# A change to a kernel

A Trainium2 kernel in raw Bass. Each change is traced through the code before it is run; then its result is given, and at the end why.

## The inputs

From the reference program:

~~~python
D_MODEL = 1024
BATCH = 1
SEQ = 256
DEPTH = 1
HEAD_DIM = 64
FOX_HEADS = 8
DIFF_HEADS = 4
FOX_WIDTH = FOX_HEADS * HEAD_DIM
DIFF_WIDTH = DIFF_HEADS * 2 * HEAD_DIM
MIX_WIDTH = FOX_WIDTH + DIFF_WIDTH
IN_WIDTH = 3 * FOX_WIDTH + FOX_HEADS + 3 * DIFF_WIDTH
D_FF = ((8 * D_MODEL // 3 + 255) // 256) * 256
BLOCK_Q = 128
EPS = 1e-6
PLE_DIM = 256
SGU_CHUNK = 128
SGU_GROUPS = 8
SGU_WIDTH = D_MODEL
SGU_GROUP_DIM = SGU_WIDTH // SGU_GROUPS
ATT_HEADS = 16
ATT_WIDTH = ATT_HEADS * HEAD_DIM
MOBA_BLOCK = 256
MOBA_TOPK = 3
Q_CHUNK = 64
REL_BUCKETS = 32
REL_MAX_DIST = 1024
D_FF_2 = 4 * D_MODEL
SPLITS = (SGU_WIDTH, SGU_WIDTH, ATT_WIDTH, ATT_WIDTH, ATT_WIDTH, D_MODEL, D_MODEL)
IN_COLS = sum(SPLITS)
_gather_blocks = jax.vmap(jax.vmap(lambda blocks, idx: blocks[idx]))
_drawn_inputs = setup_inputs
def setup_inputs(seed=0):
    out = dict(first_inputs(seed))
    for name, value in second_inputs(seed + 1).items():
        if name != "x":
            out[name + "_2"] = value
    return out
def setup_inputs(seed=0):
    import zlib
    import numpy as np
    out = dict(_drawn_inputs(seed))
    spreads = {}
    factors = {'ln1_g': 8.0,
     'ln2_g': 8.0,
     'b_f': 8.0,
     'fox_qk_g': 8.0,
     'diff_qk_g': 8.0,
     'diff_lam': 3.128,
     'diff_norm_g': 25.732,
     'ln_v_g_2': 41.912,
     'ln_v_b_2': 64.0,
     'norm_ple_g_2': 200.0,
     'norm_mix_g_2': 8.0,
     'b_sgu_spatial_2': 8.0,
     'rel_bias_2': 27.093,
     'norm_ffn_g_2': 8.0,
     'p_2': 8.0,
     'w_ple_gate_2': 8.0,
     'w_ple_proj_2': 8.0}
    for name, (base, spread) in spreads.items():
        noise = np.random.default_rng([zlib.crc32(name.encode()), seed]).standard_normal(out[name].shape)
        drawn = base * np.exp(spread * noise) if base else spread * noise
        out[name] = __import__('jax').numpy.asarray(drawn.astype(out[name].dtype))
    for name, factor in factors.items():
        out[name] = (out[name] * factor).astype(out[name].dtype)
    return out
~~~

## The kernel

This version passes the check below. Parts that the changes do not touch are left out, as marked.

~~~python
from contextlib import ExitStack
from math import exp as _exp
import numpy as np
import concourse.bass as bass
from concourse import mybir
F32 = mybir.dt.float32
F32R = mybir.dt.float32r
ALU = mybir.AluOpType
ACT = mybir.ActivationFunctionType
AX = mybir.AxisListType.X
P = 128
D = 1024
S = 256
TB = S // P
KC = D // P
HD = 64
FOX, DIFF, MOBA = 8, 4, 16
GATE = HD + FOX
W = 512
DFF = 2816
DFF2 = 4096
EPS = 1e-6
MASKED = -1e30
BUCKETS = 32
LAM_INIT = 0.8 - 0.6 * _exp(0.0)
SKEW = 384
RAW, SPL = 5, 3
STAGE = 19820
C_ID, C_MASK, C_ALIBI, C_HOT = 0, 128, 384, 1408
C_ALL = C_HOT + SKEW
V_LN1, V_B1, V_LN2, V_MIX, V_FFN, V_PLE, V_BS, V_QK, V_DN = 0, 8, 24, 32, 40, 48, 56, 64, 68
V_ALL = 69
V_EARLY = V_LN2
V_C = V_ALL + 3
PAIRS = FOX // 2 + DIFF + MOBA // 2
FOX_P, DIFF_P = FOX // 2, DIFF
BETWEEN = {"fox": (2, 1, 1, 2, 2), 1: (2, 1, 1, 2, 1), 2: (2, 1, 1, 1, 1), 3: (2, 0, 1, 1, 1),
           "diff": (2, 0, 1, 0, 1), 7: (1, 0, 1, 0, 1),
           "moba": (2, 0, 1, 0, 1), 8: (2, 0, 1, 0, 0), 15: (2, 1, 1, 0, 1)}
def kind_of(u):
    return "fox" if u < FOX_P else "diff" if u < FOX_P + DIFF_P else "moba"
def plan():
    tiles, slabs, order = [], [], []
    def tile(name, n, chunks, operand, width=W):
        tiles.append(dict(name=name, n=n, K=chunks, operand=operand, width=width))
        return len(tiles) - 1
    def slab(T, weight, col, k0, chunks=4, width=W):
        s = len(slabs)
        slabs.append(dict(weight=weight, row=k0 * P, chunks=chunks, col=col, cols=width))
        return [("piece", dict(T=T, k=k0 + j, slab=s, off=j * width, first=j == 0, last=j == chunks - 1))
                for j in range(chunks)]
    def whole(name, n, weight, col, operand, width=W):
        T = tile(name, n, KC, operand, width)
        return slab(T, weight, col, 0, 4, width) + slab(T, weight, col, 4, 4, width) + [("evac", T)]
    def long(name, n, weight, operand, chunks):
        T = tile(name, n, chunks, operand)
        out = []
        for k0 in range(0, chunks, 4):
            out += slab(T, weight, n * W, k0, min(4, chunks - k0))
        return out + [("evac", T)]
    def halves(name, weight, col, operand, ahead, between, after=()):
        Ts = [tile(name, n, KC, operand) for n in range(2)]
        out = slab(Ts[0], weight, col, 0) + ahead + slab(Ts[1], weight, col + W, 0) + between
        for n, T in enumerate(Ts):
            out += slab(T, weight, col + n * W, 4) + [("evac", T)] + (after[n] if after else [])
        return out
    def insert(items, *at):
        out = list(items)
        for pos, steps in sorted(at, reverse=True, key=lambda x: x[0]):
            out[pos:pos] = steps
        return out
    def attention(us, filler, late=()):
        filler = list(filler)
        def fill(n):
            out = []
            while n > 0 and filler:
                it = filler.pop(0)
                out.append(it)
                n -= it[0] in ("piece", "ada")
            while filler and filler[0][0] not in ("piece", "ada"):
                out.append(filler.pop(0))
            return out
# ... lines 83 to 105 left out
    def turns(kind, n, pairs):
        return [("turn", (kind, n, h)) for h in pairs]
    def parts(kind, n, pairs):
        return [("part", (kind, n, h)) for h in pairs]
    ada = [("ada", j) for j in range(3 * KC)]
    fox = [tile("fox", n, KC, "h") for n in range(2)]
    def column(j):
        return [("col", j), ("part0", j)]
    def rows(j):
        return [("chunk", j), ("rows", j)]
    early = [("split", None)]
# ... lines 117 to 123 left out
            order += {KC - 4: [("setup", 0)], KC - 3: early + [("relbias", 0)]}.get(j, [])
        elif j == KC - 2:
            order += [pair[0], *early, ("vectors", 0)]
            second = pair[1]
        else:
            order += [pair[0], ("evac", fox[0]), second, pair[1], ("evac", fox[1])]
    order += early + [("fgate", 0), ("unit", 0), ("logf", 0), ("unit", 1)]
    now = whole("fox", 2, "w_in", 2 * W, "h")
    order += insert(now, (4, early), (6, [("heads", 0)]))
    tail = []
    for n in range(3):
        tail += whole("diff", n, "w_in", 3 * W + FOX + n * W, "h")
    tail = insert(tail, (11, [("unit", 2)]), (20, [("unit", 3)]), (23, ada[8:10]))
    wo = [tile("w_out", n, KC, "mix") for n in range(2)]
# ... lines 138 to 149 left out
        width = min(W, DFF - n * W)
# ... lines 151 to 200 left out
            held = tiles[it[1]["T"]]["name"] == "w_out" and it[1]["k"] == 4 and tiles[it[1]["T"]]["n"] == 1
# ... lines 202 to 212 left out
TILES, SLABS, ORDER, TURNS = plan()
assert [p["slab"] for kind, p in ORDER if kind == "piece" and p["first"]] == list(range(len(SLABS)))
LAST_SLAB = {p["T"]: p["slab"] for kind, p in ORDER if kind == "piece"}
STREAM = [it for it in ORDER if it[0] in ("split", "ada", "chunk")]
STREAM_AT = {it: n for n, it in enumerate(STREAM)}
def transfers(it):
    return 2 if it[0] == "chunk" else 1
def spread(ap, n):
    return bass.AP(tensor=ap.tensor, offset=ap.offset, ap=[list(d) for d in ap.ap] + [[0, n]])
def backwards(ap):
    d = [list(x) for x in ap.ap]
    step, n = d[-1]
    return bass.AP(tensor=ap.tensor, offset=ap.offset + step * (n - 1), ap=d[:-1] + [[-step, n]])
def twice(ap):
    d = [list(d) for d in ap.ap]
    return bass.AP(tensor=ap.tensor, offset=ap.offset, ap=[d[0], [0, TB], d[1]])
def slabs_before(step, operand):
    n = 0
    for it in ORDER:
        if it == step:
            return n
        if it[0] == "piece" and it[1]["last"] and TILES[it[1]["T"]]["operand"] == operand:
            n = it[1]["slab"] + 1
    raise ValueError(step)
def turned_head(u, i):
    k = kind_of(u)
    if k == "fox":
        return 2 * u + i
    if k == "diff":
        return FOX + u - FOX_P
    return FOX + DIFF + 2 * (u - FOX_P - DIFF_P) + i
def pair_of_turned(j):
    if j < FOX:
        return j // 2
    if j < FOX + DIFF:
        return FOX_P + j - FOX
    return FOX_P + DIFF_P + (j - FOX - DIFF) // 2
def build(nc, A, out):
    ctx = ExitStack()
    with ctx:
        def sem(name):
            return ctx.enter_context(nc.semaphore(name))
        def sb(name, shape, dt=F32, where=None):
            return (where or ctx).enter_context(nc.sbuf_tensor(name, shape, dt))
        PS = ctx.enter_context(nc.psum_tensor("PS", [P, 8, W], F32))
        skew = nc.dram_tensor("skew_dram", [MOBA, SKEW], F32, kind="Internal")
        g_dram = nc.dram_tensor("g_dram", [2, D], F32, kind="Internal")
        whi = sb("whi", [P, SPL, 4 * W], F32R)
        wlo = sb("wlo", [P, SPL, 4 * W], F32R)
# ... lines 262 to 270 left out
        AB = sb("AB", [P, 4, KC], F32, g)
# ... lines 272 to 295 left out
        _ = sb("setup_space", [P, 1472], F32, gg)
# ... lines 297 to 299 left out
        _ = sb("relrow_space", [P, 1024], F32, gg)
# ... lines 301 to 335 left out
        pp = sb("pp", [P, TB, D], F32, g)
        gfin = sb("gfin", [P, D], F32, g)
        fin = sb("fin", [P, TB, D], F32, g)
        thp = sb("thp", [P, 2, TB, W], F32, g)
        g.close()
        _ = sb("stage_space", [P, STAGE])
# ... lines 342 to 353 left out
        expo = sb("expo", [P, 16])
# ... lines 355 to 358 left out
        nss = sb("nss", [P, 6, TB, 2])
        nrs = sb("nrs", [P, 6, TB])
        nrs2 = sb("nrs2", [P, 6, TB])
# ... lines 362 to 368 left out
        rows_done = sem("rows_done")
        ada_used = sem("ada_used")
        gemm_done = sem("gemm_done")
# ... lines 372 to 412 left out
        sums_made = sem("sums_made")
        norm_rs = sem("norm_rs")
# ... lines 415 to 458 left out
        x_done = sem("x_done")
# ... lines 460 to 464 left out
        ple_th = sem("ple_th")
# ... lines 466 to 484 left out
        p_ps = sem("p_ps")
        p_hi = sem("p_hi")
        p_lo = sem("p_lo")
        pp_in = sem("pp_in")
        gfin_in = sem("gfin_in")
        out_made = sem("out_made")
        out_done = sem("out_done")
        act_step = sem("act_step")
        dve_step = sem("dve_step")
        pool_step = sem("pool_step")
        def slab_view(t, slot, s):
            m = SLABS[s]
            return t[:, slot, 0:m["chunks"] * m["cols"]]
        def home(s):
            return (s // 2 % SPL, s % 2) if s < KC else ((s - KC // 2) % SPL, 0)
        def split_view(t, s):
            slot, half = home(s)
            return t[:, slot, half * 2 * W:half * 2 * W + SLABS[s]["chunks"] * SLABS[s]["cols"]]
        def slabs_under(s):
            slot, half = home(s)
            under = [e for e in range(s) if home(e)[0] == slot and (e >= KC or s >= KC or home(e)[1] == half)]
            return under[-1] + 1 if under else 0
        def landed(eng, it):
            n = STREAM_AT[it]
            eng.wait_ge(raw_in[n % RAW], 16 * sum(transfers(STREAM[m]) for m in range(n % RAW, n + 1, RAW)))
            return n % RAW
        def bank0(T):
            return 2 * (T % 2)
        def tile_ps(T):
            return PS[:, bank0(T):bank0(T) + TB, 0:TILES[T]["width"]]
        def complete(eng, T):
            if T == 0:
                eng.wait_ge(first_done, 1)
            else:
                eng.wait_ge(gemm_done, LAST_SLAB[T] + 1)
        def by_rows(T):
            return TILES[T]["name"] in ("w_out", "ple") and TILES[T]["n"] == 1
        def rows_complete(eng, T, t):
            if by_rows(T) and t == 0:
                eng.wait_ge(rows_done, 1 if TILES[T]["name"] == "w_out" else 2)
            else:
                complete(eng, T)
        def tile_readers(T):
            name, n = TILES[T]["name"], TILES[T]["n"]
            if name in ("fox", "diff"):
                j = n + (0 if name == "fox" else 3)
                return [(tok_in, j + 1)] + ([(sq_in, n + 1 + (0 if name == "fox" else 2))] if n < 2 else [])
            if name in ("q", "k", "vatt"):
                return [(tok2_in, 2 * ("q", "k", "vatt").index(name) + n + 1)]
            if name in ("w_out2", "ff2"):
                return [(x_done, 2 * ((4 if name == "w_out2" else 6) + n + 1))]
            if name in ("w_out", "down"):
                return [(scaled, 2 * ((0 if name == "w_out" else 2) + n + 1))]
            s, before = {"gate": (r_in, 0), "up": (hid_in, 0), "v": (v_in, 0), "u": (u_in, 0), "ga": (ga_th, 0),
                         "gb": (gb_in, 0), "ff1": (relu_in, 0), "ple_proj": (pp_in, 0), "ple": (ple_th, 0)}[name]
            return [(s, before + n + 1)]
        def turn_bank(q):
            return 4 + (q % 4 if q >= 2 else q % 2)
        def chunk_bank(j):
            return 6 + j % 2
        def row_of(j):
            return mod[:, 0, j % 2 * 256:(j % 2 + 1) * 256]
# ... lines 547 to 560 left out
        def is_affine(key):
            return key[0] == "norm" and key[1] == 1
        def affine(key):
            h = 2 * (key[2] % 2)
            return affb[:, h:h + 2, :]
        def gain_of(key, c):
            kind, n, h = key
            if kind == "norm" and n >= 2:
                v = (V_MIX, V_FFN, V_PLE)[n - 2] + 2 * h + c
                return col[:, v:v + 1]
            if kind == "diff":
                return col[:, V_ALL + 2:V_ALL + 3]
            return 0.5 if kind == "merge" else None
        def heads_of(u):
            k = kind_of(u)
            if k == "moba":
                c = (u - FOX_P - DIFF_P) * P
                return tok2[:, 0, :, c:c + P], tok2[:, 1, :, c:c + P], 0.125, 1.0, (tok2_in, 4)
            j = 0 if k == "fox" else 3
            c = (u if k == "fox" else u - FOX_P) * P
            gq, gk = (V_ALL, V_QK + 1) if k == "fox" else (V_ALL + 1, V_QK + 3)
            return (tok1[:, j, :, c:c + P], tok1[:, j + 1, :, c:c + P],
                    col[:, gq:gq + 1], col[:, gk:gk + 1], (qk_ready, 2 if k == "fox" else 4))
        def scores_sb(u):
            return (sc2 if kind_of(u) == "moba" else sc1)[:, u % 2]
        def probs_T(u):
            return pt2 if kind_of(u) == "moba" else pt1
        def heads_bank(u):
            return 7 if kind_of(u) == "moba" else 4
        def probs_bank(u, n):
            return (4, 6)[n] if kind_of(u) == "moba" else 6
        def squares_of(n, t, h):
            if n in (3, 4):
                return mod[:, t, :]
            return (None, xnb, xnb, None, None, fin)[n][:, t, h * W:(h + 1) * W]
        NSETUP = 6
        NROWS = 10
        QB = ((0, P), (P, 3 * P))
        block = ctx.enter_context(nc.Block())
        @block.sync
        def _(sp):
            for n, it in enumerate(STREAM):
                if it == ("chunk", 0):
                    sp.dma_start(x[:, :, :], A["x"][0].rearrange("(t p) d -> p t d", p=P)).then_inc(x_in, 16)
                elif it == ("split", 4):
                    for name, v in (("ln2_g", V_LN2), ("norm_mix_g_2", V_MIX), ("norm_ffn_g_2", V_FFN),
                                    ("norm_ple_g_2", V_PLE)):
                        sp.dma_start(vec[v:v + KC, :], A[name].rearrange("a (r q) -> (a r) q", q=P)).then_inc(vec_in, 16)
                    sp.dma_start(vec[V_BS:V_BS + KC, :], A["b_sgu_spatial_2"][0]).then_inc(vec_in, 16)
                elif it == ("split", 3):
                    for name, r in (("fox_qk_g", V_QK), ("diff_qk_g", V_QK + 2)):
                        for h in range(2):
                            sp.dma_start(vec[r:r + 2, h * HD:(h + 1) * HD], A[name][0]).then_inc(vec_in, 16)
                    sp.dma_start(vec[V_DN:V_DN + 1, :], A["diff_norm_g"]).then_inc(vec_in, 16)
                elif it == ("split", 2):
                    for r in (0, HD):
                        sp.dma_start(wfg[:, :, r:r + FOX], A["w_in"][0, :, 3 * W:3 * W + FOX].rearrange("(c p) h -> p c h", p=P)
                                     ).then_inc(gate_w_in, 16)
                if n >= RAW:
                    kind, i = STREAM[n - RAW]
                    if kind == "ada":
                        sp.wait_ge(ada_used, i - KC + 1)
                    elif kind == "chunk":
                        sp.wait_ge(rows_ps, i + 1)
                    else:
                        sp.wait_ge(lo_made, i + 1)
                if it[0] == "chunk":
                    dst = raw[:, n % RAW, :].rearrange("p (k a c) -> p k a c", k=KC, a=2)
                    for a in range(2):
                        c = a * D + it[1] * P
                        sp.dma_start(dst[:, :, a, :], A["w_ada"][0, :, c:c + P].rearrange("(k p) c -> p k c", p=P)
                                     ).then_inc(raw_in[n % RAW], 16)
                    continue
                if it[0] == "ada":
                    pack, k = divmod(it[1], KC)
                    w, dst = A["w_ada"], raw[:, n % RAW, :]
                    src = w[0, k * P:(k + 1) * P, pack * 4 * W:(pack + 1) * 4 * W]
                else:
                    m = SLABS[it[1]]
                    src = A[m["weight"]][0, m["row"]:m["row"] + m["chunks"] * P,
                                         m["col"]:m["col"] + m["cols"]].rearrange("(c p) n -> p c n", p=P)
                    dst = slab_view(raw, n % RAW, it[1]).rearrange("p (c n) -> p c n", c=m["chunks"])
                sp.dma_start(dst, src).then_inc(raw_in[n % RAW], 16)
            for n in range(2 * TB):
                t, h = divmod(n, 2)
                sp.wait_ge(out_made, n + 1)
                sp.dma_start(out[0, t * P:(t + 1) * P, h * W:(h + 1) * W], fin[:, t, h * W:(h + 1) * W]
                             ).then_inc(out_done, 16)
            sp.wait_ge(out_done, 16 * 2 * TB)
        @block.tensor
        def _(pe):
            reader = {}
            def take(*banks):
                for b in banks:
                    for s, v in reader.pop(b, ()):
                        pe.wait_ge(s, v)
            def products(out_ap, pairs):
                for n, (a, b) in enumerate(pairs):
                    last = pe.matmul(out_ap, a, b, start=(n == 0), stop=(n == len(pairs) - 1))
                return last
            def operand_ready(T, k):
                name = TILES[T]["operand"]
                if name == "mix":
                    if k < 4:
                        pe.wait_ge(mix_lo, k + 1)
                    else:
                        pe.wait_ge(turn_lo, TURNS[("diff", 0, (k - 4) // 2)] + 1)
                elif TILES[T]["name"] in ("fox", "diff"):
                    pe.wait_ge(part_lo, k + 1)
                elif name == "p":
                    pe.wait_ge(p_lo, 1)
                elif name == "hid":
                    kind = "hid" if TILES[T]["K"] == DFF // P else "hid2"
                    pe.wait_ge(turn_lo, TURNS[(kind, k // 4, k % 4 // 2)] + 1)
                else:
                    tn = TILES[T]["name"]
                    key = {"gate": ("norm", 1), "up": ("norm", 1),
                           "w_out2": ("merge",), "ff1": ("norm", 3), "ple": ("norm", 4)}.get(tn, ("norm", 2))
                    key = ("merge", k // 4, k % 4 // 2) if key == ("merge",) else (*key, k // 2)
                    pe.wait_ge(turn_lo, TURNS[key] + 1)
            def operand(T, k, t):
                name = TILES[T]["operand"]
                big = hidT1 if TILES[T]["K"] == DFF // P else hidT2
                src = {"h": hT, "mix": mixT, "p": pT, "hid": big}[name]
                return src[:, 0, k, t * P:(t + 1) * P], src[:, 1, k, t * P:(t + 1) * P]
            for it in ORDER:
                kind, i = it
                if kind == "piece":
# ... lines 689 to 691 left out
                        pe.wait_ge(hi_made, s + 1)
                        pe.wait_ge(lo_made, s + 1)
                    if k == 0 and T >= 2:
                        for ready in tile_readers(T - 2):
                            pe.wait_ge(*ready)
                    operand_ready(T, k)
                    def product(k, off, t):
                        wh = split_view(whi, s)[:, off:off + width]
                        wl = split_view(wlo, s)[:, off:off + width]
                        ah, al = operand(T, k, t)
                        o = PS[:, bank0(T) + t, 0:width]
                        end = k == TILES[T]["K"] - 1
                        pe.matmul(o, ah, wh, start=(k == 0), stop=False)
                        pe.matmul(o, ah, wl, start=False, stop=False)
                        return pe.matmul(o, al, wh, start=False, stop=end)
                    if s == LAST_SLAB[T] and by_rows(T):
                        if not i["first"]:
                            continue
                        for k2 in range(k + 1, k + 4):
                            operand_ready(T, k2)
                        for t in range(TB):
                            for j in range(4):
                                last = product(k + j, off + j * width, t)
                            if t == 0:
                                last.then_inc(rows_done, 1)
                        last.then_inc(gemm_done, 1)
                        continue
                    for t in range(TB):
                        last = product(k, off, t)
                    if i["last"]:
                        last.then_inc(gemm_done, 1)
                    elif (T, k) == (0, KC - 1):
                        last.then_inc(first_done, 1)
                elif kind == "cond":
                    pe.wait_ge(cond_in, 32)
# ... lines 727 to 940 left out
        def _(act):
# ... lines 942 to 945 left out
            act.dma_start(vec[V_B1:V_B1 + 2 * KC, :], A["b_ada"][:, 0:2 * D].rearrange("a (r q) -> (a r) q", q=P)
                          ).then_inc(early_in, 16)
            def squares(n, h):
                if n == 1:
                    act.wait_ge(rel_out, 16)
                if n in (3, 4):
                    act.wait_ge(sums_made, 4 * (n - 1) + 2 * h)
                for t in range(TB):
                    act.wait_ge(x_done, 2 * (2 * n - 2 + h) + t + 1)
                    act.activation(squares_of(n, t, h), x[:, t, h * W:(h + 1) * W], ACT.Square,
                                   accum_out=nss[:, n, t, h:h + 1]).then_inc(sums_made, 1)
            for it in ORDER:
                kind, i = it
                if kind == "split":
                    slot = landed(act, it)
                    if slabs_under(i):
                        act.wait_ge(gemm_done, slabs_under(i))
                    act.activation(split_view(whi, i), slab_view(raw, slot, i), ACT.Copy).then_inc(hi_made, 1)
                elif kind == "sums0":
                    act.wait_ge(x_in, 16)
                    act.activation(xn1[:, 0, :], x[:, 0, :], ACT.Square, accum_out=nss[:, 0, 0, 0:1]).then_inc(sums0_made, 1)
                elif kind == "rows":
                    act.wait_ge(rows_ps, i + 1)
                    if i >= 2:
                        act.wait_ge(col_ps, i - 1)
                    act.activation(row_of(i), PS[:, 4 + i % 2, 0:256], ACT.Copy).then_inc(row_in, 1)
                elif kind == "part0":
                    act.wait_ge(aff_made, i + 1)
                    act.activation(hT[:, 0, i, :], aff1[:, i % 2, :], ACT.Copy).then_inc(part_hi, 1)
                elif kind == "cond":
                    act.wait_ge(c_col, 1)
                    act.activation(cond[:, 0, :], col[:, V_C:V_C + KC], ACT.Tanh, scale=0.5).then_inc(cond_th, 1)
                elif kind == "setup":
                    act.wait_ge(zeroed, 1)
                    act.wait_ge(gate_w_in, 32)
                    act.activation(wfgs[:, 0], wfg[:, :, :], ACT.Copy).then_inc(wfg_hi, 1)
                elif kind == "lam":
                    act.wait_ge(lam_dot, 1)
                    act.activation(lam[:, 2:4], lam[:, 0:2], ACT.Exp).then_inc(lam_exp, 1)
                elif kind == "sums" and i != (5, 0):
                    squares(*i)
                elif kind == "norm" and i == 0:
                    act.wait_ge(norm_rs, 1)
                    act.activation(xn1[:, 0, :], x[:, 0, :], ACT.Copy, scale=nrs[:, 0, 0:1]).then_inc(xn_act, 1)
                elif kind == "part" or kind == "turn" and not is_affine(i):
                    q = TURNS[i]
                    _, _, dst, c0 = turn_of(i)
                    b = turn_bank(q)
                    hi = dst[:, 0, c0:c0 + 2, :]
                    if dst is hT and slabs_before(it, "h"):
                        act.wait_ge(gemm_done, slabs_before(it, "h"))
                    if kind == "part":
                        act.wait_ge(turn_aff, q_affine(i) + 1)
                        act.activation(hi, affine(i), ACT.Copy).then_inc(turn_hi, 1)
                    else:
                        act.wait_ge(turned, q + 1)
# ... lines 1002 to 1071 left out
                elif kind == "pT":
                    act.wait_ge(p_ps, 1)
                    act.activation(pT[:, 0].rearrange("p c s -> p (c s)"), PS[:, 4, :], ACT.Copy).then_inc(p_hi, 1)
                elif kind == "evac":
                    T = i
                    name, n, width = TILES[T]["name"], TILES[T]["n"], TILES[T]["width"]
                    ps, cols = tile_ps(T), slice(n * W, (n + 1) * W)
                    rs, half_rs = nrs, nrs2
                    def rows(out, func, factor, n):
                        act.wait_ge(norm_rs, n)
                        for t in range(TB):
                            last = act.activation(out[:, t, :], PS[:, bank0(T) + t, :], func, scale=factor[:, n, t:t + 1])
                        return last
                    if name in ("fox", "diff", "v", "u", "q", "k", "vatt", "ga", "gb", "gate", "ff1", "ple_proj"):
                        complete(act, T)
                    if name in ("fox", "diff"):
                        j = n + (0 if name == "fox" else 3)
                        act.activation(tok1[:, j], ps, ACT.Copy).then_inc(tok_in, 1)
                        if n < 2:
                            m = n + (0 if name == "fox" else 2)
                            if m:
                                act.wait_ge(hss_in, m)
                            act.activation(sq[:, :, :], ps, ACT.Square).then_inc(sq_in, 1)
                    elif name == "v":
                        rows(vb[:, :, cols], ACT.Gelu_apprx_tanh, rs, 2).then_inc(v_in, 1)
                    elif name == "u":
                        rows(ub[:, :, cols], ACT.Gelu_apprx_tanh, rs, 2).then_inc(u_in, 1)
# ... lines 1099 to 1108 left out
                    elif name == "gb":
                        act.wait_ge(sgu_ps, 2)
                        rows(vb[:, :, cols], ACT.Tanh, half_rs, 2).then_inc(gb_in, 1)
                    elif name == "gate":
                        if n:
                            act.wait_ge(r_in, n)
                        act.activation(th1[:, :, 0:width], ps, ACT.Tanh, scale=0.5).then_inc(gate_th, 1)
                    elif name == "ff1":
                        if n >= 2:
                            act.wait_ge(turned, TURNS[("hid2", n - 2, 1)] + 1)
                        act.activation(hid2[:, n % 2], ps, ACT.Relu).then_inc(relu_in, 1)
                    elif name == "ple_proj":
                        act.activation(pp[:, :, cols], ps, ACT.Copy).then_inc(pp_in, 1)
                    elif name == "ple":
                        act.wait_ge(norm_rs, 4)
                        for t in range(TB):
                            rows_complete(act, T, t)
                            act.activation(thp[:, n, t, :], PS[:, bank0(T) + t, :], ACT.Tanh,
                                           scale=half_rs[:, 4, t:t + 1]).then_inc(ple_th, 1)
                            if (n, t) == (1, 0):
                                squares(5, 0)
        @block.vector
        def _(dve):
            own = [0]
            def then(ins):
                ins.then_inc(dve_step, 1)
                own[0] += 1
                dve.wait_ge(dve_step, own[0])
            def whole(t):
                return t.bitcast(F32)
            dve.memset(table[BUCKETS:BUCKETS + 1, :], MASKED).then_inc(table_set, 1)
            for it in ORDER:
                kind, i = it
                if kind == "split":
                    slot = landed(dve, it)
                    dve.wait_ge(hi_made, i + 1)
                    if slabs_under(i):
                        dve.wait_ge(gemm_done, slabs_under(i))
                    dve.tensor_tensor(split_view(wlo, i), slab_view(raw, slot, i),
                                      whole(split_view(whi, i)), ALU.subtract).then_inc(lo_made, 1)
# ... lines 1149 to 1218 left out
                    def columns(b, j0):
                        return PS[:, b, :].rearrange("p (c j r) -> p j c r", c=4, j=4)[:, j0:j0 + 2, :, 0]
# ... lines 1221 to 1227 left out
                elif kind == "norm" and i == 0:
                    dve.wait_ge(norm_rs, 1)
                    dve.tensor_scalar(xn1[:, 1, :], x[:, 1, :], nrs[:, 0, 1:2], None, ALU.mult).then_inc(xn_dve, 1)
                elif kind == "norm" and i == 1:
                    for t in range(TB):
                        dve.wait_ge(rs1_made, t + 1)
                        dve.tensor_scalar(diag[:, t, :], ident, nrs[:, 1, t:t + 1], None, ALU.mult).then_inc(diag_made, 1)
                elif kind == "final":
                    dve.wait_ge(gfin_in, 16)
                    for t in range(TB):
                        dve.wait_ge(norm_rs, 5 + t)
                        for h in range(2):
                            cols = slice(h * W, (h + 1) * W)
                            dve.scalar_tensor_tensor(out=fin[:, t, cols], in0=x[:, t, cols], scalar=nrs[:, 5, t:t + 1],
                                                     in1=gfin[:, cols], op0=ALU.mult, op1=ALU.mult
                                                     ).then_inc(out_made, 1)
                elif kind == "turn" and is_affine(i):
                    q, b, c0 = TURNS[i], turn_bank(TURNS[i]), 2 * i[2]
                    dve.wait_ge(turned, q + 1)
                    dve.wait_ge(ab_made, 1)
                    if i[2] >= 2:
                        dve.wait_ge(turn_lo, q - 1)
# ... lines 1250 to 1422 left out
                elif kind == "evac":
                    T = i
# ... lines 1425 to 1471 left out
                    elif name == "ff1":
                        dve.wait_ge(relu_in, n + 1)
                        h = hid2[:, n % 2]
                        dve.tensor_tensor(h, h, h, ALU.mult).then_inc(hid2_in, 1)
                    elif name == "ple":
                        dve.wait_ge(pp_in, 2)
                        for t in range(TB):
                            dve.wait_ge(ple_th, 2 * n + t + 1)
                            then(dve.scalar_tensor_tensor(out=thp[:, n, t, :], in0=thp[:, n, t, :], scalar=1.0,
                                                          in1=pp[:, t, cols], op0=ALU.add, op1=ALU.mult))
                            dve.scalar_tensor_tensor(out=x[:, t, cols], in0=thp[:, n, t, :], scalar=0.5,
                                                     in1=x[:, t, cols], op0=ALU.mult, op1=ALU.add).then_inc(x_done, 1)
        @block.gpsimd
        def _(pool):
            own = [0]
            def then(ins):
                ins.then_inc(pool_step, 1)
                own[0] += 1
                pool.wait_ge(pool_step, own[0])
            def inverse_root(dst, sums, width):
                then(pool.tensor_scalar(dst, sums, 1.0 / width, EPS, ALU.mult, ALU.add))
                n = dst.shape[-1]
                return pool.tensor_tensor(dst, dst, expo[:, 0:n], ALU.pow)
# ... lines 1495 to 1500 left out
            for it in ORDER:
# ... lines 1502 to 1506 left out
                        pool.dma_start(mod[32 * j:32 * j + 32, 1:3, :],
                                       bass.AP(tensor=bias.tensor, offset=bias.offset + (4 + j) * W,
                                               ap=[[0, 32], [4 * W, 2], [1, W]])).then_inc(late_bias_in, 16)
                    pool.dma_start(alibi[:, :, :], A["constants"][:, C_ALIBI:C_HOT].rearrange("p (h k) -> p h k", h=DIFF)
                                   ).then_inc(alibi_in, 16)
                elif kind == "final":
                    for t in range(TB):
                        c = slice(t, t + 1)
                        pool.wait_ge(sums_made, 4 * 4 + 2 + t + 1)
                        then(pool.tensor_tensor(nss[:, 5, c, 0], nss[:, 5, c, 0], nss[:, 5, c, 1], ALU.add))
                        inverse_root(nrs[:, 5, c], nss[:, 5, c, 0], D).then_inc(norm_rs, 1)
                elif kind == "norm":
                    n = i
                    if n == 1:
                        for t in range(TB):
                            pool.wait_ge(sums_made, 3 + t)
                            then(pool.tensor_tensor(nss[:, 1, t:t + 1, 0], nss[:, 1, t:t + 1, 0], nss[:, 1, t:t + 1, 1], ALU.add))
                            last = inverse_root(nrs[:, 1, t:t + 1], nss[:, 1, t:t + 1, 0], D)
                            last.then_inc(rs1_made, 1)
                        continue
                    if n:
                        pool.wait_ge(sums_made, 4 * n)
                        then(pool.tensor_tensor(nss[:, n, :, 0], nss[:, n, :, 0], nss[:, n, :, 1], ALU.add))
                    else:
# ... lines 1531 to 1547 left out
                    elif n == 2:
                        pool.wait_ge(gemm_done, slabs_before(("norm", 2), "hid"))
                        pool.wait_ge(x_done, 8)
                        pool.dma_start(ws[:, :, :], A["w_sgu_spatial_2"][0].rearrange("g t s -> t g s")
                                       ).then_inc(ws_in, 16)
# ... lines 1553 to 1555 left out
                        pool.wait_ge(score_ps, 2 * PAIRS)
                        pool.dma_start(pin[:, :, :], A["p_2"][0, 0].rearrange("(t p) f -> p t f", p=P)).then_inc(p_in, 16)
                    elif n == 4:
                        pool.wait_ge(gemm_done, slabs_before(("norm", 4), "hid"))
                        pool.dma_start(gfin[:, :], A["norm_final_g_2"].rearrange("(a d) -> a d", a=1).to_broadcast([P, D])
                                       ).then_inc(gfin_in, 16)
                elif kind == "unit":
                    pool.wait_ge(hss_in, i + 1)
                    inverse_root(hrs[:, i, :], hss[:, i, :], HD).then_inc(hrs_made, 1)
                elif kind == "grow":
                    pool.wait_ge(mod_in, 1 + i)
                    pool.dma_start(g_dram.ap()[i].rearrange("(j w) -> j w", j=2), mod[64 * i:64 * i + 64:32, 1 + i, :]
                                   ).then_inc(g_out, 16)
# ... lines 1569 to 1571 left out
                    else:
                        pool.wait_ge(gemm_done, slabs_before(it, "hid"))
                    pool.dma_start((g1row, g2row[:, :])[i], g_dram.ap()[i:i + 1, :].to_broadcast([P, D])
                                   ).then_inc((g1_row, g2_row)[i], 16)
                elif kind == "diffnorm":
                    c = slice(2 * TB * i, 2 * TB * (i + 1))
                    pool.wait_ge(dsq_in, 2 * i + 2)
                    inverse_root(drs[:, c], dss[:, c], 2 * HD).then_inc(drs_made, 1)
                elif kind == "spatial":
                    pool.wait_ge(ws_in, 16)
# ... lines 1582 to 1596 left out
def q_affine(key):
    return key[2]
# ... lines 1599 to 1614 left out
_INS = ["x", "c", "ln1_g", "ln2_g", "w_ada", "b_ada", "w_in", "b_f", "fox_qk_g", "diff_qk_g", "diff_lam",
# ... lines 1616 to 1618 left out
def kernel(**inputs):
# ... lines 1620 to 1623 left out
    for name in _INS + ["constants"]:
        a = constants() if name == "constants" else np.ascontiguousarray(inputs[name])
        arrays[f"in_{name}"] = a
        args[name] = nc.dram_tensor(f"in_{name}", a.shape, mybir.dt.from_np(a.dtype), kind="ExternalInput").ap()
    result = nc.dram_tensor("out_x", (1, S, D), F32, kind="ExternalOutput").ap()
# ... lines 1629 to 1632 left out
~~~

## The check

Each version is built for the chip and then run in the instruction-level simulator with its race detector on. The run must end, and the outputs must be finite and agree with the reference within bounds. A version can fail by a data race, a semaphore race, a deadlock, NaN or inf, wrong values, a read of memory that it has not written, or a refusal by the build. The simulator fills memory that was never written with NaN and refuses most reads of bytes that still belong to an earlier tile.

## Change 1, to the kernel above

~~~diff
--- before.py
+++ after.py
@@ -127,7 +127,7 @@
             second = pair[1]
         else:
             order += [pair[0], ("evac", fox[0]), second, pair[1], ("evac", fox[1])]
-    order += early + [("fgate", 0), ("unit", 0), ("logf", 0), ("unit", 1)]
+    order += early + [("fgate", 0), ("unit", 0), ("unit", 1), ("logf", 0)]
     now = whole("fox", 2, "w_in", 2 * W, "h")
     order += insert(now, (4, early), (6, [("heads", 0)]))
     tail = []
@@ -488,6 +488,8 @@
         pp_in = sem("pp_in")
         gfin_in = sem("gfin_in")
         out_made = sem("out_made")
+        out_act = sem("out_act")
+        gain_in = sem("gain_in")
         out_done = sem("out_done")
         act_step = sem("act_step")
         dve_step = sem("dve_step")
@@ -519,9 +521,14 @@
                 eng.wait_ge(gemm_done, LAST_SLAB[T] + 1)
         def by_rows(T):
             return TILES[T]["name"] in ("w_out", "ple") and TILES[T]["n"] == 1
+        def row_parts(T, t):
+            name, n, width = (TILES[T][v] for v in ("name", "n", "width"))
+            if (name, n, t) == ("ple", 1, 1):
+                return [(bank0(T) + 1, 0, W // 2), (turn_bank(TURNS[("norm", 4, 0)]), W // 2, W)]
+            return [(bank0(T) + t, 0, width)]
         def rows_complete(eng, T, t):
-            if by_rows(T) and t == 0:
-                eng.wait_ge(rows_done, 1 if TILES[T]["name"] == "w_out" else 2)
+            if by_rows(T) and (t == 0 or len(row_parts(T, t)) > 1):
+                eng.wait_ge(rows_done, 1 if TILES[T]["name"] == "w_out" else 2 + t)
             else:
                 complete(eng, T)
         def tile_readers(T):
@@ -643,7 +650,7 @@
                 sp.dma_start(dst, src).then_inc(raw_in[n % RAW], 16)
             for n in range(2 * TB):
                 t, h = divmod(n, 2)
-                sp.wait_ge(out_made, n + 1)
+                sp.wait_ge((out_act, out_made)[h], t + 1)
                 sp.dma_start(out[0, t * P:(t + 1) * P, h * W:(h + 1) * W], fin[:, t, h * W:(h + 1) * W]
                              ).then_inc(out_done, 16)
             sp.wait_ge(out_done, 16 * 2 * TB)
@@ -695,11 +702,12 @@
                         for ready in tile_readers(T - 2):
                             pe.wait_ge(*ready)
                     operand_ready(T, k)
-                    def product(k, off, t):
-                        wh = split_view(whi, s)[:, off:off + width]
-                        wl = split_view(wlo, s)[:, off:off + width]
+                    def product(k, off, t, part):
+                        b, c0, c1 = part
+                        wh = split_view(whi, s)[:, off + c0:off + c1]
+                        wl = split_view(wlo, s)[:, off + c0:off + c1]
                         ah, al = operand(T, k, t)
-                        o = PS[:, bank0(T) + t, 0:width]
+                        o = PS[:, b, 0:c1 - c0]
                         end = k == TILES[T]["K"] - 1
                         pe.matmul(o, ah, wh, start=(k == 0), stop=False)
                         pe.matmul(o, ah, wl, start=False, stop=False)
@@ -710,14 +718,18 @@
                         for k2 in range(k + 1, k + 4):
                             operand_ready(T, k2)
                         for t in range(TB):
-                            for j in range(4):
-                                last = product(k + j, off + j * width, t)
-                            if t == 0:
-                                last.then_inc(rows_done, 1)
+                            for part in row_parts(T, t):
+                                for j in range(4):
+                                    last = product(k + j, off + j * width, t, part)
+                                if (t, part[2]) != (TB - 1, W):
+                                    last.then_inc(rows_done, 1)
                         last.then_inc(gemm_done, 1)
                         continue
+                    if k == 0 and row_parts(T, 1)[-1][0] > 3:
+                        take(row_parts(T, 1)[-1][0])
                     for t in range(TB):
-                        last = product(k, off, t)
+                        for part in row_parts(T, t):
+                            last = product(k, off, t, part)
                     if i["last"]:
                         last.then_inc(gemm_done, 1)
                     elif (T, k) == (0, KC - 1):
@@ -954,6 +966,11 @@
                     act.wait_ge(x_done, 2 * (2 * n - 2 + h) + t + 1)
                     act.activation(squares_of(n, t, h), x[:, t, h * W:(h + 1) * W], ACT.Square,
                                    accum_out=nss[:, n, t, h:h + 1]).then_inc(sums_made, 1)
+            half_rs = nrs2
+            def last_squares(m, t, h, c0, c1):
+                act.wait_ge(x_done, 16 + m)
+                act.activation(thp[:, h, t, c0:c1], x[:, t, h * W + c0:h * W + c1], ACT.Square, scale=1.0 / 32,
+                               accum_out=nss[:, 0, 0, 0:1] if c0 else nss[:, 5, t, h:h + 1]).then_inc(sums_made, 1)
             for it in ORDER:
                 kind, i = it
                 if kind == "split":
@@ -982,8 +999,22 @@
                 elif kind == "lam":
                     act.wait_ge(lam_dot, 1)
                     act.activation(lam[:, 2:4], lam[:, 0:2], ACT.Exp).then_inc(lam_exp, 1)
-                elif kind == "sums" and i != (5, 0):
+                elif kind == "sums" and i[0] != 5:
                     squares(*i)
+                elif kind == "final":
+                    last_squares(3, 0, 1, 0, W)
+                    act.wait_ge(ple_th, 4)
+                    act.wait_ge(gemm_done, len(SLABS))
+                    part = row_parts(len(TILES) - 1, 1)[1]
+                    act.activation(thp[:, 1, 1, W // 2:W], PS[:, part[0], 0:W // 2], ACT.Tanh,
+                                   scale=half_rs[:, 4, 1:2]).then_inc(ple_th, 1)
+                    last_squares(4, 1, 1, 0, W // 2)
+                    last_squares(5, 1, 1, W // 2, W)
+                    for t in range(TB):
+                        act.wait_ge(norm_rs, 5 + t)
+                        act.wait_ge(gain_in, t + 1)
+                        act.activation(fin[:, t, 0:W], fin[:, t, 0:W], ACT.Copy, scale=nrs[:, 5, t:t + 1]
+                                       ).then_inc(out_act, 1)
                 elif kind == "norm" and i == 0:
                     act.wait_ge(norm_rs, 1)
                     act.activation(xn1[:, 0, :], x[:, 0, :], ACT.Copy, scale=nrs[:, 0, 0:1]).then_inc(xn_act, 1)
@@ -1076,7 +1107,7 @@
                     T = i
                     name, n, width = TILES[T]["name"], TILES[T]["n"], TILES[T]["width"]
                     ps, cols = tile_ps(T), slice(n * W, (n + 1) * W)
-                    rs, half_rs = nrs, nrs2
+                    rs = nrs
                     def rows(out, func, factor, n):
                         act.wait_ge(norm_rs, n)
                         for t in range(TB):
@@ -1123,10 +1154,12 @@
                         act.wait_ge(norm_rs, 4)
                         for t in range(TB):
                             rows_complete(act, T, t)
-                            act.activation(thp[:, n, t, :], PS[:, bank0(T) + t, :], ACT.Tanh,
+                            b, c0, c1 = row_parts(T, t)[0]
+                            act.activation(thp[:, n, t, c0:c1], PS[:, b, 0:c1 - c0], ACT.Tanh,
                                            scale=half_rs[:, 4, t:t + 1]).then_inc(ple_th, 1)
                             if (n, t) == (1, 0):
-                                squares(5, 0)
+                                last_squares(1, 0, 0, 0, W)
+                                last_squares(2, 1, 0, 0, W)
         @block.vector
         def _(dve):
             own = [0]
@@ -1233,14 +1266,16 @@
                         dve.wait_ge(rs1_made, t + 1)
                         dve.tensor_scalar(diag[:, t, :], ident, nrs[:, 1, t:t + 1], None, ALU.mult).then_inc(diag_made, 1)
                 elif kind == "final":
+                    right = slice(W, D)
                     dve.wait_ge(gfin_in, 16)
-                    for t in range(TB):
-                        dve.wait_ge(norm_rs, 5 + t)
-                        for h in range(2):
-                            cols = slice(h * W, (h + 1) * W)
-                            dve.scalar_tensor_tensor(out=fin[:, t, cols], in0=x[:, t, cols], scalar=nrs[:, 5, t:t + 1],
-                                                     in1=gfin[:, cols], op0=ALU.mult, op1=ALU.mult
-                                                     ).then_inc(out_made, 1)
+                    dve.wait_ge(x_done, 16 + 5)
+                    then(dve.tensor_tensor(fin[:, 1, right], x[:, 1, right], gfin[:, right], ALU.mult))
+                    dve.wait_ge(norm_rs, 5)
+                    dve.scalar_tensor_tensor(out=fin[:, 0, right], in0=x[:, 0, right], scalar=nrs[:, 5, 0:1],
+                                             in1=gfin[:, right], op0=ALU.mult, op1=ALU.mult).then_inc(out_made, 1)
+                    dve.wait_ge(norm_rs, 6)
+                    dve.tensor_scalar(fin[:, 1, right], fin[:, 1, right], nrs[:, 5, 1:2], None, ALU.mult
+                                      ).then_inc(out_made, 1)
                 elif kind == "turn" and is_affine(i):
                     q, b, c0 = TURNS[i], turn_bank(TURNS[i]), 2 * i[2]
                     dve.wait_ge(turned, q + 1)
@@ -1475,12 +1510,15 @@
                         dve.tensor_tensor(h, h, h, ALU.mult).then_inc(hid2_in, 1)
                     elif name == "ple":
                         dve.wait_ge(pp_in, 2)
-                        for t in range(TB):
-                            dve.wait_ge(ple_th, 2 * n + t + 1)
-                            then(dve.scalar_tensor_tensor(out=thp[:, n, t, :], in0=thp[:, n, t, :], scalar=1.0,
-                                                          in1=pp[:, t, cols], op0=ALU.add, op1=ALU.mult))
-                            dve.scalar_tensor_tensor(out=x[:, t, cols], in0=thp[:, n, t, :], scalar=0.5,
-                                                     in1=x[:, t, cols], op0=ALU.mult, op1=ALU.add).then_inc(x_done, 1)
+                        parts = [(t, c0, c1) for t in range(TB) for _, c0, c1 in row_parts(T, t)]
+                        for m, (t, c0, c1) in enumerate(parts):
+                            c = slice(n * W + c0, n * W + c1)
+                            th = thp[:, n, t, c0:c1]
+                            dve.wait_ge(ple_th, 2 * n + m + 1)
+                            then(dve.scalar_tensor_tensor(out=th, in0=th, scalar=1.0, in1=pp[:, t, c],
+                                                          op0=ALU.add, op1=ALU.mult))
+                            dve.scalar_tensor_tensor(out=x[:, t, c], in0=th, scalar=0.5, in1=x[:, t, c],
+                                                     op0=ALU.mult, op1=ALU.add).then_inc(x_done, 1)
         @block.gpsimd
         def _(pool):
             own = [0]
@@ -1510,11 +1548,17 @@
                     pool.dma_start(alibi[:, :, :], A["constants"][:, C_ALIBI:C_HOT].rearrange("p (h k) -> p h k", h=DIFF)
                                    ).then_inc(alibi_in, 16)
                 elif kind == "final":
-                    for t in range(TB):
-                        c = slice(t, t + 1)
-                        pool.wait_ge(sums_made, 4 * 4 + 2 + t + 1)
-                        then(pool.tensor_tensor(nss[:, 5, c, 0], nss[:, 5, c, 0], nss[:, 5, c, 1], ALU.add))
-                        inverse_root(nrs[:, 5, c], nss[:, 5, c, 0], D).then_inc(norm_rs, 1)
+                    first = nss[:, 5, :, 0]
+                    pool.wait_ge(sums_made, 4 * 4 + 2)
+                    then(pool.tensor_scalar(first, first, EPS, None, ALU.add))
+                    pool.wait_ge(sums_made, 4 * 4 + 3)
+                    then(pool.tensor_tensor(first[:, 0:1], first[:, 0:1], nss[:, 5, 0, 1:2], ALU.add))
+                    pool.tensor_tensor(nrs[:, 5, 0:1], first[:, 0:1], expo[:, 0:1], ALU.pow).then_inc(norm_rs, 1)
+                    pool.wait_ge(sums_made, 4 * 4 + 4)
+                    then(pool.tensor_tensor(first[:, 1:2], first[:, 1:2], nss[:, 5, 1, 1:2], ALU.add))
+                    pool.wait_ge(sums_made, 4 * 4 + 5)
+                    then(pool.tensor_tensor(first[:, 1:2], first[:, 1:2], nss[:, 0, 0, 0:1], ALU.add))
+                    pool.tensor_tensor(nrs[:, 5, 1:2], first[:, 1:2], expo[:, 0:1], ALU.pow).then_inc(norm_rs, 1)
                 elif kind == "norm":
                     n = i
                     if n == 1:
@@ -1559,6 +1603,11 @@
                         pool.wait_ge(gemm_done, slabs_before(("norm", 4), "hid"))
                         pool.dma_start(gfin[:, :], A["norm_final_g_2"].rearrange("(a d) -> a d", a=1).to_broadcast([P, D])
                                        ).then_inc(gfin_in, 16)
+                elif kind == "sums" and i == (5, 0):
+                    pool.wait_ge(gfin_in, 16)
+                    for t in range(TB):
+                        pool.wait_ge(x_done, 16 + t + 1)
+                        pool.tensor_tensor(fin[:, t, 0:W], x[:, t, 0:W], gfin[:, 0:W], ALU.mult).then_inc(gain_in, 1)
                 elif kind == "unit":
                     pool.wait_ge(hss_in, i + 1)
                     inverse_root(hrs[:, i, :], hss[:, i, :], HD).then_inc(hrs_made, 1)
~~~

### Trace

1. Hunks in order.
- Order list: ("unit", 1) now precedes ("logf", 0).
- New semaphores out_act and gain_in.
- row_parts splits ple n=1, row block 1, over two PSUM banks; rows_complete gets value 2 + t.
- SP output waits alternate between out_act and out_made.
- PE: product takes a part, rows_done gets one more increment, take on the extra bank.
- ACT: last_squares, a "final" branch, ple evac reads the first part, scratch moves from fin to thp.
- DVE: final reshaped, ple evac loops over three parts.
- Pool: final works on means, new ("sums", (5, 0)) branch writes fin[:, t, 0:512].

2. Order swap. Could unit 1 wait on something behind logf? Pool waits hss_in >= 2. ACT's fox evacs write sq, and the second waits hss_in 1; both evacs stand before this point. The bodies of fgate and logf are left out, so only the printed waits can be tested: they look backwards.

3. rows_done. For w_out n=1 every part ends at 512: t=0 increments to 1, t=1 matches (TB - 1, W) and does not. For ple n=1: t=0 gives 2, t=1 with part end 256 gives 3, the part ending at 512 goes to gemm_done. rows_complete waits 1 for w_out t=0, 2 for ple t=0, 3 for ple t=1, and w_out t=1 still uses gemm_done. Counts agree.

4. Matmul shapes. The second part reads weights off+256 to off+512 and writes PS[:, b, 0:256], fp32, inside one bank. k=0 starts each bank separately. Does a start in one bank harm the other group? The Trainium skill's PSUM page confines the clearing to the bank written, and the two parts lie in different banks. In the last slab k+j and off + j*width visit chunks 4 to 7, stop falls on k=7 for each part.

5. Extra bank: turn_bank(q) for ("norm", 4, 0), one of 4 to 7. Could the turn's readers still be on it? PE's operand_ready(T, 0) waits turn_lo >= q+1 before the take, and take also pops recorded readers. Turns 1 to 3 of norm 4 have q+1 to q+3, hence the other three banks. The pT step uses bank 4, but it feeds ple_proj; DVE's first x_done of ple needs pp_in 2, and that work belongs in front. The exact order lines are left out. For other tiles row_parts returns banks up to 3, so no take is made.

6. Who reads which bank late? ACT reads bank0+1 after rows_done 3, while PE writes bank b only. ACT reads b after gemm_done len(SLABS). One increment per slab is made, and a by-rows slab increments once, so the total equals len(SLABS). row_parts(len(TILES) - 1, 1)[1] needs ple 1 to be the last tile; the lines that create it are left out, but its final evac and "final" position fit.

7. ple_th. n=0 gives 1, 2. n=1 gives 3 and 4 in evac, 5 in ACT's final. DVE waits 2n+m+1: 1, 2, then 3, 4, 5. DVE stays in its evac until 5. ACT in final first waits x_done 19, produced by DVE part 0 after ple_th 3, then its own ple_th 4, then gemm_done. No backward edge, so no hang.

8. x_done. Base 16; ple 0 makes 17, 18; the three parts make 19, 20, 21. last_squares(m) waits 17 to 21 for (t,h) = (0,0), (1,0), (0,1), (1,1) left, (1,1) right. Each reads the matching columns. Its scratch thp[:, h, t, c0:c1] was last read by the very DVE instruction whose increment is awaited, so neither write nor read overlaps. The late tanh writes thp[:, 1, 1, 256:512], while DVE works on 0:256 at most.

9. sums_made. Earlier norms bring 16. The five squares bring 17, 18, 19, 20, 21 on ACT's queue, which the Trainium skill's TensorE page calls strict FIFO for ScalarE. Pool waits 18, 19, 20, 21. At 18 it adds EPS to nss[:, 5, :, 0], both elements written. ACT may then write nss[:, 5, 0, 1], which lies between them but is another word: is this a conflict? The stride-2 pattern names bytes disjoint from it. nss[:, 0, 0, 0] is reused by m=5; its norm-0 reader finished before norm_rs 1, which ACT waited for long before.

10. Value. Square with scale 1/32 gives x²/1024, so the sums are means; EPS enters once per row block; pow uses expo[:, 0:1] as inverse_root did. Row 0 adds two halves; row 1 adds the left half, the third quarter and nss[:, 0, 0, 0]. Every dependent Pool step passes through then. norm_rs goes 4 to 5 to 6 in that order.

11. fin left. Pool waits gfin_in 16 and x_done 17, 18, then writes x times gfin. This write is earlier than the old first fin write, which followed rows_done 2. Could the aliased region still be live? gfin's DMA itself waited for all "hid" slabs before norm 4, pp_in 2 precedes x_done 17, and hT cannot lie under fin, because the older squares wrote fin while row block 1's matmuls still read hT. The full layout is left out. No printed reader remains. Pool touches x[:, t, 0:512], DVE writes 512 onwards.

12. The new Pool branch needs ("sums", (5, 0)) in ORDER. The removed test i != (5, 0) named exactly that entry, and (5, 1) is now served by final. Pool has SBUF operands only, legal there.

13. ACT final: waits norm_rs 5+t and gain_in t+1, scales fin in place, out_act to 1, 2. DVE final: x_done 21, product into fin[:, 1, right] through then, norm_rs 5 for row 0, norm_rs 6 for row 1, out_made 1, 2. SP waits out_act t+1 for h=0 and out_made t+1 for h=1; each counter has one producer in order of t. All four quarters of the output are covered.

14. Names: half_rs is now set before the loop and serves gb, ple and final. The ACT final branch sits before any other use; DVE's row_parts lists parts (0,0,512), (1,0,256), (1,256,512).

15. Forecast: no fault follows from the printed lines. The riskiest new access is PE's accumulation into the turn bank, closed by `operand_ready` waiting turn_lo and by `take`; second is the earlier Pool write of fin, closed by gfin_in and x_done. Remaining doubt sits in the left-out order and layout.

Verdict before the run: it passes the check (chance of passing: 83 in 100).

### Result

The version passed the check. It also gave the right result on a Trainium2 chip.

## Why change 1 passed

A near version failed with a data race:

~~~text
RaceCondition: Single-core race (core 0)
READ(gfin) without proper synchronization with prior op WRITE(gfin) that updates gfin_in to 16, but this READ only waited on gfin_in >= 0. The prior op is SDMA packets on SWDGE queue 0 (qPoolDynamic) engines 0,1,2,3,4,5,6,7,8,9,10,11,12,13,14,15 (#21 on engine 0).
Prior Instruction I-7948 :  PL DMACopy wait:S[gemm_done]>=120 out=[dt.float32@gfin_set:[[1024, 128], [1, 1024]]] in=[dt.float32@in_norm_final_g_2_set:[[0, 128], [1, 1024]]] queue=qPoolDynamic mode=Copy oob_is_err=True cce_op=AluOpType.bypass single_packet=False ant_dge_precooked=False  update:S[gfin_in]+=16
[cut]
~~~

From that version to this one:

~~~diff
--- before.py
+++ after.py
@@ -1268,4 +1268,5 @@
                 elif kind == "final":
                     right = slice(W, D)
+                    dve.wait_ge(gfin_in, 16)
                     dve.wait_ge(x_done, 16 + 5)
                     then(dve.tensor_tensor(fin[:, 1, right], x[:, 1, right], gfin[:, right], ALU.mult))
@@ -1273,5 +1274,5 @@
                     dve.scalar_tensor_tensor(out=fin[:, 0, right], in0=x[:, 0, right], scalar=nrs[:, 5, 0:1],
                                              in1=gfin[:, right], op0=ALU.mult, op1=ALU.mult).then_inc(out_made, 1)
-                    dve.wait_ge(norm_rs, 5 + 1)
+                    dve.wait_ge(norm_rs, 6)
                     dve.tensor_scalar(fin[:, 1, right], fin[:, 1, right], nrs[:, 5, 1:2], None, ALU.mult
                                       ).then_inc(out_made, 1)
~~~

The easiest place to break is the read of `gfin` in the vector engine's "final" branch. `gfin` is filled by a DMA that Pool issues, and only `gfin_in` reaching 16 says that it has landed. The change adds a second reader, Pool's product into `fin[:, t, 0:W]`, and lets the vector engine multiply `x[:, 1, right]` by `gfin[:, right]` before any `norm_rs` wait.

Each reader has its own wait: `pool.wait_ge(gfin_in, 16)` in the `("sums", (5, 0))` branch and `dve.wait_ge(gfin_in, 16)` in the vector "final" branch. The near version lacked the second. The message names exactly this: a read of `gfin` that "only waited on gfin_in >= 0" against the DMACopy whose update is `S[gfin_in]+=16`. `x_done` at 21 cannot stand in for it, since the vector engine produces that count itself and no printed wait on its path there follows from the DMA.

The rule comes from the message and from the Trainium skill's DMA page: data has landed only when the full completion count has arrived. The other differing line, `5 + 1` against `6`, is the same value and changes nothing. The remaining new risks are closed too: each `last_squares` follows the `x_done` of its own part, and the split row has its own `rows_done` and `ple_th` counts.

The trace in hindsight. The forecast was right. The deciding count work is in steps 3, 7, 8 and 9, which recount correctly: `rows_done` 2 and 3, `ple_th` to 5, `x_done` 17 to 21, `sums_made` 17 to 21.

One sentence of step 11 is too broad: after `x_done` 17 the vector engine may still write `x[:, 1, 0:512]`. Pool reads only row block 0 then and waits for 18 before row block 1, so the step's conclusion holds. Step 13 is incomplete: it lists the vector waits as "x_done 21" and the two `norm_rs` values, and leaves out `dve.wait_ge(gfin_in, 16)`, the line that the near version lacked. Step 11 treats `gfin_in` for Pool only.

Steps 2, 5, 6 and 11 rested partly on left-out order or layout. The pass settles the doubts of 5, 6 and 11 for the checker: the borrowed bank, `ple` as the last tile, and the earlier write of `fin`. It also settles step 2's order swap.

To carry over. When a change moves or adds a reader of a DMA-filled buffer, check on each reading engine for a wait on that DMA's full completion count, or for a wait that follows from it; a count that the reading engine produces itself does not replace it.
